# A change to a kernel

A Trainium2 kernel in raw Bass. Each change is traced through the code before it is run; then its result is given, and at the end why.

## The inputs

From the reference program:

~~~python
D_MODEL = 1024
BATCH = 1
SEQ = 512
DEPTH = 1
DEC_BATCH = 8
DEC_SEQ = 1
PAST_LEN = 4096
PAGE_SIZE = 128
MIX = D_MODEL
RET_WIDTH = MIX // 2
RET_HEADS = 4
RET_DK = RET_WIDTH // RET_HEADS
RET_DV = RET_WIDTH // RET_HEADS
RET_CHUNK = 128
CONV_WIDTH = MIX - RET_WIDTH
CONV_K = 3
IN_COLS = 4 * RET_WIDTH + 3 * CONV_WIDTH
ROPE_BASE = 10000.0
PEER_HEADS = 8
PEER_NKEYS = 128
PEER_NEXPERTS = PEER_NKEYS * PEER_NKEYS
PEER_DKEY = 256
PEER_HALF = PEER_DKEY // 2
PEER_TOPK = 16
PEER_BLOCK = 128
N_MOD = 6
EPS = 1e-6
kernel_name = "hybrid_retention_shortconv_peer_step"
_drawn_inputs = setup_inputs
def setup_inputs(seed: int = 0) -> dict:
    key = jax.random.key(seed)
    ks = jax.random.split(key, 24)
    f32 = jnp.float32
    nrm = lambda k, shape, s: jax.random.normal(k, shape, f32) * s
    D = D_MODEL
    return {
        "x_prompt": nrm(ks[0], (BATCH, SEQ, D), 1.0),
        "x_sample": nrm(ks[1], (DEC_BATCH, DEC_SEQ, D), 1.0),
        "c_prompt": nrm(ks[2], (BATCH, D), 1.0),
        "c_sample": nrm(ks[3], (DEC_BATCH, D), 1.0),
        "state_ret": nrm(ks[4], (DEPTH, DEC_BATCH, RET_HEADS, RET_DK, RET_DV), 0.5),
        "cache_conv": nrm(ks[5], (DEPTH, DEC_BATCH, CONV_K - 1, CONV_WIDTH), 1.0),
        "w_ada": nrm(ks[6], (DEPTH, D, N_MOD * D), 0.5 * D ** -0.5),
        "b_ada": nrm(ks[7], (DEPTH, N_MOD * D), 0.01),
        "g_pre1": 1.0 + nrm(ks[8], (DEPTH, D), 0.05),
        "g_post1": 1.0 + nrm(ks[9], (DEPTH, D), 0.05),
        "g_pre2": 1.0 + nrm(ks[10], (DEPTH, D), 0.05),
        "g_post2": 1.0 + nrm(ks[11], (DEPTH, D), 0.05),
        "w_in": nrm(ks[12], (DEPTH, D, IN_COLS), D ** -0.5),
        "w_out": nrm(ks[13], (DEPTH, MIX, D), MIX ** -0.5),
        "conv_w": nrm(ks[14], (DEPTH, CONV_K, CONV_WIDTH), CONV_K ** -0.5),
        "conv_b": nrm(ks[15], (DEPTH, CONV_WIDTH), 0.01),
        "w_q": nrm(ks[16], (DEPTH, D, PEER_HEADS * PEER_DKEY), D ** -0.5),
        "sub_keys": nrm(ks[17], (DEPTH, PEER_HEADS, 2, PEER_NKEYS, PEER_HALF), PEER_HALF ** -0.5),
        "u_tab": nrm(ks[18], (DEPTH, PEER_NEXPERTS, D), D ** -0.5),
        "v_tab": nrm(ks[19], (DEPTH, PEER_NEXPERTS, D), PEER_HEADS ** -0.5),
    }
def setup_inputs(seed=0):
    import zlib
    import numpy as np
    out = dict(_drawn_inputs(seed))
    spreads = {}
    factors = {'g_post2': 3.875, 'conv_b': 3.468}
    for name, (base, spread) in spreads.items():
        noise = np.random.default_rng([zlib.crc32(name.encode()), seed]).standard_normal(out[name].shape)
        drawn = base * np.exp(spread * noise) if base else spread * noise
        out[name] = __import__('jax').numpy.asarray(drawn.astype(out[name].dtype))
    for name, factor in factors.items():
        out[name] = (out[name] * factor).astype(out[name].dtype)
    return out
~~~

## The kernel

This version passes the check below. Parts that the changes do not touch are left out, as marked.

~~~python
from contextlib import ExitStack
import numpy as np
import concourse.bass as bass
from concourse import mybir
F32 = mybir.dt.float32
F32R = mybir.dt.float32r
U32 = mybir.dt.uint32
ALU = mybir.AluOpType
ACT = mybir.ActivationFunctionType
AX = mybir.AxisListType
P = 128
D = 1024
KD = D // P
SEQ = 512
NS = 8
T = SEQ + NS
TH = T // 2
RH = 4
CHUNKS = SEQ // P
CK = 3
PAST = 4096
EPS = 1e-6
WC = 256
WB = WC // P
NSLOT = 3
PH = 8
NK = 128
TOPK = 16
HK = PH * TOPK
TT = 128
EDGES = (0, 128, 256, 384, 512, T)
TILES = len(EDGES) - 1
SCATTERED = 3
ND = EDGES[SCATTERED]
TG = T - ND
GROUPS = ((128, 8), (0, 64), (64, 64))
CH = TT // 4
NCH = ND // CH
GB = 4
# ... lines 40 to 48 left out
LOWEST = -3.0e38
# ... lines 50 to 58 stand in the diff
    order += [(ADA, n) for n in range(ADA_AT[2], ADA_AT[3])]
    order += [(WQ, n) for n in range(1, 2 * PH * P // WC)]
    return order
def search_buffers(sb, stack, tag):
    def new(name, shape, dt=F32):
        return sb(stack, tag + name, shape, dt)
    return dict(us=new("us", [P, NW, KD * P]), keys=new("keys", [P, 2 * PH, NK]),
                gate=new("gate", [TT, TILES, HK]), where=new("where", [TT, TILES, HK], U32),
                row=new("row", [TT, 2, HK], U32), token=new("token", [P, 2]),
# ... lines 68 to 89 left out
        last = nc.vector.max(top[:, j, 0:8], s[:, j, :])
# ... lines 91 to 95 left out
        last = nc.vector.match_replace(s2[:, j, :], top[:, j, 0:8], s[:, j, :], LOWEST)
# ... lines 97 to 104 left out
        last = nc.vector.max(top[:, j, 8:16], s2[:, j, :])
# ... lines 106 to 110 left out
        last = nc.vector.max_index(topi[:, j, 8:16], top[:, j, 8:16], s2[:, j, :])
# ... lines 112 to 132 left out
        last = nc.vector.tensor_tensor(
            cand[:, :, AT[r]:AT[r] + m * w].rearrange("p h (a b) -> p h a b", b=w),
            both[:, 0, :, r:r + m].unsqueeze(3).to_broadcast([TT, n, m, w]),
            both[:, 1, :, 0:w].unsqueeze(2).to_broadcast([TT, n, m, w]), ALU.add)
# ... lines 137 to 140 left out
        last = nc.vector.max(best[:, j, 0:8], cand[:, j, :])
# ... lines 142 to 146 left out
        last = nc.vector.match_replace(cand2[:, j, :], best[:, j, 0:8], cand[:, j, :], LOWEST)
# ... lines 148 to 154 left out
        last = nc.vector.max(best[:, j, 8:16], cand2[:, j, :])
# ... lines 156 to 162 left out
        last = nc.vector.max_index(pos[:, j, 8:16], best[:, j, 8:16], cand2[:, j, :])
# ... lines 164 to 206 left out
        step(nc.vector.scalar_tensor_tensor(io["row"][:, i - SCATTERED, ks], pick[:, 0, :], float(NK), pick[:, 1, :], ALU.mult, ALU.add))
# ... lines 208 to 211 left out
    wide, tall, base = (T, TG, GB * ND + EDGES[i] - ND) if i >= SCATTERED else (ND, CH, i * TT * GB)
# ... lines 213 to 217 left out
    at = token[0:TT, 0:1] if i >= SCATTERED else token[0:TT, 1:2]
    nc.vector.tensor_scalar(where, flat, at, None, ALU.add).then_inc(io["pick_ok"], 1)
def build(nc, xT, cT, w_ada, b_ada, gains, w_in, w_out, w_q, keysT, utab, vtab, s0, conv_s, conv_w,
# ... lines 221 to 223 left out
    with outer:
        def sb(stack, name, shape, dt=F32, side="left"):
            return stack.enter_context(nc.sbuf_tensor(name, shape, dt, side=side))
        def sem(name):
            return outer.enter_context(nc.semaphore(name))
        x = sb(outer, "x", [P, KD, T])
        h = sb(outer, "h", [P, KD, T])
        mod = sb(outer, "mod", [P, 6 * KD, 1 + NS])
        cst = sb(outer, "cst", [P, 4, P])
        gain = sb(outer, "gain", [P, 4, KD])
        co = sb(outer, "co", [P, 4, KD, 1 + NS])
        tsm = sb(outer, "tsm", [P, KD, NS])
        rs = sb(outer, "rs", [P, T])
        ones, ident, iota = cst[:, 0, :], cst[:, 1, :], cst[:, 2, :]
        ps = outer.enter_context(nc.psum_tensor("ps", [P, 8, 512], F32))
# ... lines 239 to 242 left out
        def residual(note, await_step, m, slot, x_ok):
# ... lines 244 to 248 left out
            for k in range(KD + 1):
# ... lines 250 to 252 left out
                if k:
                    await_step(scaled[k - 1])
                    nc.vector.scalar_tensor_tensor(
                        x[:, k - 1, 0:SEQ], m[:, k - 1, 0:SEQ], co[:, slot, k - 1, 0:1], x[:, k - 1, 0:SEQ],
                        ALU.mult, ALU.add).then_inc(x_ok, 1)
# ... lines 258 to 263 stand in the diff
                  starts=starts, yT=yT, ret_p=ret_p, conv_p=conv_p, ret_s=ret_s, conv_so=conv_so,
                  gates=gates_dram, ahead=ahead_dram, cleared=[sem(f"cleared{i}") for i in range(SCATTERED)],
# ... lines 266 to 268 left out
        shared.close()
# ... lines 270 to 275 stand in the diff
        mixer_stage(nc, sem, sb, pair, halves, residual, on_chip, hh, hl, qp, io,
                    {ADA: w_ada, WIN: w_in, WOUT: w_out, WQ: w_q})
        peer_stage(nc, sem, sb, pair, halves, residual, on_chip, hh, hl, packed, qp, io)
def mixer_stage(nc, sem, sb, pair, halves, residual, on_chip, hh, hl, qp, io, w_dram):
    x, h, mod, cst, gain, co, tsm, rs, ps = on_chip
    ones, ident = cst[:, 0, :], cst[:, 1, :]
    stack = ExitStack()
    with stack:
        scr = qp[:, 0:KD, :]
        qk = qp[:, KD:2 * KD, :].rearrange("p (a h) t -> p a h t", a=2)
        mix = h
        vt = sb(stack, "vt", [P, CHUNKS, RH * P])
        vs = sb(stack, "vs", [P, RH * P])
        ext = sb(stack, "ext", [P, RH, CK - 1 + SEQ])
        exs = sb(stack, "exs", [P, RH, CK, NS])
        tg = sb(stack, "tg", [P, 4, T])
        dec = sb(stack, "dec", [P, 2, SEQ])
        kde = sb(stack, "kde", [P, RH, CHUNKS])
        pr = sb(stack, "pr", [P, CHUNKS, SEQ])
        kd = sb(stack, "kd", [P, CHUNKS, P])
        so = sb(stack, "so", [P, RH, P])
        wr = sb(stack, "wr", [P, NSLOT, KD, WC])
        wh = sb(stack, "wh", [P, 2, KD, WC], F32R)
        wl = sb(stack, "wl", [P, 2, KD, WC], F32R)
# ... lines 300 to 304 left out
        cs = sb(stack, "cs", [P, KD, 1 + NS])
        cp = sb(stack, "cp", [P, KD, 2 * (1 + NS)], F32R)
        rows = sb(stack, "rows", [2 * (1 + NS), 2, WC])
        both = sb(stack, "both", [2 * (1 + NS), 1 + NS])
        bad = sb(stack, "bad", [P, 6 * KD])
        cw = sb(stack, "cw", [P, RH, CK + 1])
# ... lines 311 to 319 stand in the diff
        stored = sem("mixer_stored")
# ... lines 321 to 323 left out
        both_ok = sem("both_ok")
        mod_mm = sem("mod_mm")
        row_ok = sem("row_ok")
        turn_mm = sem("turn_mm")
        mod_ok = sem("mod_ok")
        wh_ok = sem("wh_ok")
        wl_ok = sem("wl_ok")
        sq_ok = sem("sq_ok")
        ss_mm = sem("ss_mm")
        ms_ok = sem("ms_ok")
        rt_ok = sem("rt_ok")
        hk_ok = sem("hk_ok")
        hh_ok = sem("hh_ok")
        hl_ok = sem("hl_ok")
# ... lines 338 to 347 left out
        blank_ok = sem("blank_ok")
# ... lines 349 to 377 left out
        def read_of(m):
            for start, s in ((Q2, qp_ok), (M0, mc_ok), (B0, conv_ok), (X0, u_ok), (C0, cg_ok), (G0, g_ok),
                             (Q0, rot_mul)):
# ... lines 381 to 395 stand in the diff
                n_v += 1
                used.append((v_mm, n_v))
            else:
                n_blocks += WB
# ... lines 400 to 412 stand in the diff
            @block.sync
            def _(sp):
# ... lines 415 to 431 stand in the diff
                    sp.dma_start(dst, io[name]).then_inc(in_misc, 16)
                for n in range(NSLOT, len(order)):
                    load(n)
                    c = n - len(order) + CLEARS
                    if c == 0:
                        sp.wait_ge(blank_ok, 1)
                    if 0 <= c < CLEARS:
# ... lines 439 to 441 left out
                        sp.dma_start(io["gates"][g:g + size, :, i * wide:(i + 1) * wide]
                                     .rearrange("g p c a t -> p g (c a t)"),
# ... lines 444 to 451 stand in the diff
                    if n == len(order) - 7:
# ... lines 453 to 455 left out
                sp.wait_ge(hl_ok, SECOND + 1 + KD)
# ... lines 457 to 460 left out
            def _(pe):
                halved = [0]
                made = [0]
# ... lines 464 to 491 stand in the diff
                    n = ada[1]
# ... lines 493 to 507 stand in the diff
                        ada_turn()
                    ada_product()
                def norm_sums(k, ready, count):
                    pe.wait_ge(ready, count)
                    for a in range(2):
                        last = nc.tensor.matmul(pair(SUMS)[:, a, :], ones, mix[:, k, a * TH:(a + 1) * TH],
# ... lines 514 to 522 stand in the diff
                                                        start=(first and q == 0), stop=(final and q == 2))
                        if final:
                            last.then_inc(proj_mm, 1)
                    for n in range(n_loads):
                        s = parts()
                        side = WB if together and n == 0 else 1
                        for first in range(0, WB, side):
                            for b in range(first, first + side):
                                m = made[0] + b - first
                                if m >= RING:
# ... lines 533 to 538 stand in the diff
                                for b in range(first, first + side):
                                    block_step(s, b, made[0] + b - first, k, k == 0, k == KD - 1)
                            made[0] += side
                            if behind:
                                for b in range(first, first + side):
                                    behind(n * WB + b)
                def out_blocks(behind):
                    convolved, retained = range(RH, KD), range(RH)
                    for n in range(D // WC):
# ... lines 548 to 552 left out
                        for b, ks in turns:
# ... lines 554 to 558 left out
                                pe.wait_ge(ve_ok, RH)
# ... lines 560 to 566 stand in the diff
                                                                start=(k == RH and q == 0),
# ... lines 568 to 579 left out
                    last.then_inc(done, 1)
# ... lines 581 to 599 stand in the diff
                    for c in range(CHUNKS + 1):
# ... lines 601 to 608 stand in the diff
                blocks(8)
# ... lines 610 to 649 left out
                ada_turn()
# ... lines 651 to 657 stand in the diff
                    for a in range(2):
                        last = nc.tensor.matmul(pair(SUMS)[:, a, :], ones, mix[:, k, a * TH:(a + 1) * TH],
# ... lines 660 to 662 left out
                ada_step(first=True)
# ... lines 664 to 670 stand in the diff
                    if k == 4:
# ... lines 672 to 678 stand in the diff
                        g = j // 4
# ... lines 680 to 686 left out
                blocks(2 * PH * P // WC, lambda k: (hl_ok, SECOND + k + 2), together=True, within=turn_within,
                       behind=scores_behind)
            @block.scalar
            def _(act):
                row = [0]
                def copy_rows(count):
                    for _ in range(count):
                        n = row[0]
# ... lines 695 to 718 stand in the diff
                            copy_rows(copies)
                act.wait_ge(in_c, 16)
# ... lines 721 to 737 stand in the diff
                    if i == V_AT + 1:
                        act.wait_ge(v_mm, 2)
                        nc.scalar.activation(vt[:], ps[:, 0:CHUNKS, :], ACT.Copy).then_inc(v_ok, 1)
                        nc.scalar.activation(vs[:], ps[:, CHUNKS, :], ACT.Copy).then_inc(v_ok, 1)
# ... lines 742 to 807 left out
                for k in range(KD):
                    act.wait_ge(x1_ok, k + 1)
                    nc.scalar.activation(mix[:, k], x[:, k], ACT.Square).then_inc(sq_ok, 1)
                    if k == 0:
# ... lines 812 to 818 stand in the diff
                    act.wait_ge(proj_mm, Q2 + b + 1)
                    nc.scalar.activation(halves(qp[:, b, :]), pair((Q2 + b) % RING), ACT.Copy).then_inc(qp_ok, 1)
                    g, rest = divmod(b - 4, 4)
                    if rest == 0 and 0 <= g < EARLY_SETS // 4:
                        if g == 0:
                            act.wait_ge(hl_ok, SECOND + 1 + KD)
# ... lines 825 to 833 left out
                            .then_inc(io["ex_ok"], 1)
# ... lines 835 to 842 stand in the diff
                                            ALU.add).then_inc(rot_ok, 1)
                pool.wait_ge(in_state, 16)
# ... lines 845 to 879 left out
            def _(dve):
# ... lines 881 to 887 left out
                def link(ins):
# ... lines 889 to 896 stand in the diff
                    if part % 3 == 1:
                        link(nc.vector.scalar_tensor_tensor(co[:, slot], m, 1.0, gb, ALU.add, ALU.mult))
                    else:
                        link(nc.vector.tensor_tensor(co[:, slot], m, gb, ALU.mult))
# ... lines 901 to 919 stand in the diff
                    nc.vector.tensor_tensor(tsm[:], tsm[:], mod[:, shift * KD:(shift + 1) * KD, 1:1 + NS],
                                            ALU.add).then_inc(hk_ok, 1)
                    for k in range(KD + 2):
                        if k < KD:
                            nc.vector.scalar_tensor_tensor(h[:, k, 0:SEQ], x[:, k, 0:SEQ], co[:, slot, k, 0:1],
                                                           rs[:, 0:SEQ], ALU.mult, ALU.mult).then_inc(hk_ok, 1)
                        if k == 1:
                            dve.wait_ge(hh_ok, first_high + 1)
                            nc.vector.tensor_tensor(hl[:, :, SEQ:T], tsm[:], hh[:, :, SEQ:T].bitcast(F32),
                                                    ALU.subtract).then_inc(hl_ok, 1)
                        if k >= 2:
                            dve.wait_ge(hh_ok, first_high + k)
                            nc.vector.scalar_tensor_tensor(
                                hl[:, k - 2, 0:SEQ], h[:, k - 2, 0:SEQ], mod[:, shift * KD + k - 2, 0:1],
                                hh[:, k - 2, 0:SEQ].bitcast(F32), ALU.add, ALU.subtract).then_inc(hl_ok, 1)
                dve.wait_ge(chi_ok, 1)
                nc.vector.tensor_tensor(cp[:, :, 1 + NS:2 * (1 + NS)], cs[:], cp[:, :, 0:1 + NS].bitcast(F32),
                                        ALU.subtract).then_inc(clo_ok, 1)
# ... lines 938 to 954 stand in the diff
                    if i < V_AT:
                        for n in range(WB * i, WB * (i + 1)):
# ... lines 957 to 962 left out
                            for lo in (0, P // 2):
                                hi = P // 2 - lo
# ... lines 965 to 1052 left out
                for i in range(1, D // WC + 1):
                    low(OUT_AT + i)
                    for k in range(WB * (i - 1), WB * i):
                        if 0 < k < KD - 1:
# ... lines 1057 to 1059 left out
                            nc.vector.tensor_tensor(mix[:, 0], mix[:, 0], mix[:, k], ALU.add).then_inc(m_sum, 1)
                inverse_rms(2)
# ... lines 1062 to 1068 stand in the diff
                iota, token = cst[:, 2, :], io["token"]
# ... lines 1070 to 1097 left out
def peer_stage(nc, sem, sb, pair, halves, residual, on_chip, hh, hl, packed, qp, io):
    x, h, mod, cst, gain, co, tsm, rs, ps = on_chip
    ones, ident, iota = cst[:, 0, :], cst[:, 1, :], cst[:, 2, :]
    NH, NA, NV, NL, NG = 3, 2, 2, 3, 4
# ... lines 1102 to 1108 left out
    GCH = 8
# ... lines 1110 to 1113 left out
    FOLD_AT, FOLD_EVERY, FOLD_LAG = 24, 10, 7
# ... lines 1115 to 1127 left out
    with stack:
        search_buffers(sb, stack, "held_")
        us, keys, gate, where, row, s, s2, ex = (io[n] for n in ("us", "keys", "gate", "where", "row", "s", "s2", "ex"))
# ... lines 1131 to 1171 left out
        g_in = [sem(f"g_in{n}") for n in range(NV)]
# ... lines 1173 to 1179 stand in the diff
        fg_ok = sem("fg_ok")
# ... lines 1181 to 1201 left out
        with nc.Block() as block:
            @block.sync
            def _(sp):
                def load(m):
                    if m >= NW:
                        sp.wait_ge(ul_ok, m - NW + 1)
                    src = io["utab"][m].rearrange("p k e -> p (k e)") if m < NK else io["vtab"][:, m - NK, :]
                    sp.dma_start(us[:, m % NW], src).then_inc(w_in[m % NW], 16)
# ... lines 1210 to 1222 left out
                def coefficients(q):
                    if q == 0:
                        for i in range(SCATTERED):
                            sp.wait_ge(scattered[i], 16 * HK)
                    if q >= NV:
                        sp.wait_ge(cl_ok, (q - NV + 1) * GB)
                    for n in range(GB * q, GB * (q + 1)):
                        sp.wait_ge(*stored(n))
                    sp.dma_start(aa[:, q % NV].rearrange("p a t -> p (a t)"), rows_of_a[q][:, 0:GB * ND])\
                        .then_inc(aa_in[q % NV], 16)
                    sp.dma_start(gt[:, q % NV], io["gates"][q]).then_inc(g_in[q % NV], 16)
# ... lines 1234 to 1361 left out
                def high(m):
                    act.wait_ge(*landed(m))
                    if m >= NH:
                        act.wait_ge(w_mm, m - NH + 1)
                    nc.scalar.activation(uh[:, m % NH], raw(m), ACT.Copy).then_inc(uh_ok, 1)
# ... lines 1367 to 1422 left out
            def _(pool):
# ... lines 1424 to 1439 left out
                for r in range(-GCH, TG):
                    if r + GCH < TG:
                        at = r + GCH
# ... lines 1443 to 1449 stand in the diff
                        nc.gpsimd.indirect_dma_start(
# ... lines 1451 to 1458 left out
            def _(dve):
# ... lines 1460 to 1472 left out
                def low():
                    m = lows[0]
                    lows[0] += 1
                    dve.wait_ge(uh_ok, m + 1)
                    nc.vector.tensor_tensor(ul[:, m % NH], raw(m), uh[:, m % NH].bitcast(F32), ALU.subtract)\
                        .then_inc(ul_ok, 1)
# ... lines 1479 to 1494 left out
                def coefficients(n):
                    q, at = divmod(n, GB)
                    dve.wait_ge(aa_in[q % NV], 16 * (q // NV + 1))
                    dve.wait_ge(g_in[q % NV], 16 * (q // NV + 1))
                    c = aa[:, q % NV, at].rearrange("p (c t) -> p c t", t=CH)
                    nc.vector.tensor_tensor(c, c, gt[:, q % NV, :, at, :], ALU.mult).then_inc(c_ok, 1)
                def low_coefficients(n):
                    dve.wait_ge(ch_ok, n + 1)
                    nc.vector.tensor_tensor(cl[:, n % NL, 0:ND], aa[:, n // GB % NV, n % GB], ch[:, n % NL].bitcast(F32),
                                            ALU.subtract).then_inc(cl_ok, 1)
                def gathered():
                    r = sums[0]
# ... lines 1507 to 1513 stand in the diff
                    if r:
# ... lines 1515 to 1634 left out
    half = P // 2
# ... lines 1636 to 1669 left out
~~~

## The check

Each version is built for the chip and then run in the instruction-level simulator with its race detector on. The run must end, and the outputs must be finite and agree with the reference within bounds. A version can fail by a data race, a semaphore race, a deadlock, NaN or inf, wrong values, a read of memory that it has not written, or a refusal by the build. The simulator fills memory that was never written with NaN and refuses most reads of bytes that still belong to an earlier tile.

## Change 1, to the kernel above

~~~diff
--- before.py
+++ after.py
@@ -50,9 +50,10 @@
 ADA, WIN, WOUT, WQ = "ada", "in", "out", "q"
 ADA_AT = [part * KD // WB for part in (0, 2, 5, 6)]
 def weight_loads():
-    order = [(ADA, n) for n in range(ADA_AT[1])]
+    shift_and_scale = [part * ADA_AT[1] // 2 + n for n in range(ADA_AT[1] // 2) for part in range(2)]
+    order = [(ADA, at) for at in shift_and_scale[:5]] + [(WIN, 0)] + [(ADA, at) for at in shift_and_scale[5:]]
     for group in (0, 1, 2, 3, 5, 6, 4):
-        order += [(WIN, group * 2 + n) for n in range(2)]
+        order += [(WIN, group * 2 + n) for n in range(2) if (group, n) != (0, 0)]
     order += [(ADA, n) for n in range(ADA_AT[1], ADA_AT[2])]
     order += [(WOUT, n) for n in range(D // WC)]
     order += [(WQ, 0)]
@@ -258,6 +259,9 @@
         packed = ExitStack()
         hh = sb(packed, "hh", [P, KD, T], F32R, "right")
         hl = sb(packed, "hl", [P, KD, T], F32R, "right")
+        first = ExitStack()
+        first_high, first_low = (sb(first, name, [P, 2, KD, WC], F32R) for name in ("first_high", "first_low"))
+        first.close()
         qp = sb(outer, "qp", [P, 2 * PH, T])
         io = dict(xT=xT, cT=cT, b_ada=b_ada, gains=gains, keysT=keysT, utab=utab, vtab=vtab, s0=s0,
                   conv_s=conv_s, conv_w=conv_w, trig=trig, decay=decay, kdecay=kdecay, consts=consts,
@@ -270,6 +274,7 @@
         on_h = h[:].rearrange("p k t -> p (k t)")
         io["s"] = on_h[0:TT, 0:2 * PH * NK].rearrange("p (j n) -> p j n", n=NK)
         io["s2"] = on_h[0:TT, 2 * PH * NK:4 * PH * NK].rearrange("p (j n) -> p j n", n=NK)
+        io |= dict(first_high=first_high, first_low=first_low)
         io["w_in_ok"] = [sem(f"w_in{n}") for n in range(NW)]
         io |= {n: sem(n) for n in ("in_keys", "s_mm", "s_ok", "settled", "best_ok", "ex_ok", "pick_ok")}
         on_chip = (x, h, mod, cst, gain, co, tsm, rs, ps)
@@ -311,9 +316,27 @@
         blank = sb(stack, "blank", [P, TT * GB // 2])
         state = scr.rearrange("p a b -> p (a b)")[:, 0:NS * RH * P]\
             .rearrange("p (b h e) -> p b h e", b=NS, h=RH)
-        w_slot = [sem(f"w_slot{n}") for n in range(NSLOT)]
-        in_x, in_c, in_cst, in_trig, in_state, in_misc = (
-            sem(n) for n in ("in_x", "in_c", "in_cst", "in_trig", "in_state", "in_misc"))
+        def as_weights(buffer):
+            return buffer.rearrange("p a b -> p (a b)")[:, 0:KD * WC].rearrange("p (k c) -> p k c", k=KD)
+        EXTRA = 4
+        raw_buffers = [wr[:, n] for n in range(NSLOT)] + [as_weights(b[:]) for b in (vt, ext, tg, pr)]
+        high_buffers = [wh[:, n] for n in range(2)] + [io["first_high"][:, n] for n in range(2)]
+        low_buffers = [wl[:, n] for n in range(2)] + [io["first_low"][:, n] for n in range(2)]
+        split_buffer, split_before = (2, 3, 1, 0, 2, 3, 1), {4: 0, 5: 1, 6: 2, 7: 6, 8: 3}
+        def raw_slot(n):
+            return n if n < NSLOT + EXTRA else (n - EXTRA - NSLOT) % NSLOT
+        def raw_count(n):
+            return 1 if n < NSLOT + EXTRA else (n - EXTRA - NSLOT) // NSLOT + 2
+        def load_before(n):
+            return n - NSLOT - EXTRA if n < 2 * NSLOT + EXTRA else n - NSLOT
+        def buffer_of(i):
+            return split_buffer[i] if i < len(split_buffer) else i % 2
+        w_slot = [sem(f"w_slot{n}") for n in range(NSLOT + EXTRA)]
+        in_x = [sem(f"in_x{n}") for n in range(KD // 2)]
+        first_ts, first_hs, first_hk, first_hh, first_hl = (
+            sem(n) for n in ("first_ts", "first_hs", "first_hk", "first_hh", "first_hl"))
+        in_c, in_cst, in_trig, in_state, in_misc = (
+            sem(n) for n in ("in_c", "in_cst", "in_trig", "in_state", "in_misc"))
         v_out = sem("v_out")
         spread_in = [sem(f"spread_in{n}") for n in range(CHUNKS)]
         in_dec = [sem(f"in_dec{hd}") for hd in range(RH)]
@@ -381,15 +404,17 @@
                 if m >= start:
                     return s, m - start + 1
         ROWS_1, ROWS_2, ROWS_3 = ADA_AT[1:]
-        SPLIT_ROWS = ROWS_2
+        PAIRS = ROWS_1 // 2
         EARLY_SETS = 12
+        def is_split(row):
+            return row < ROWS_2 and row not in (0, 4)
         order = weight_loads()
         split, used, n_v, n_blocks, n_rows, rows_at = [], [], 0, 0, 0, {}
         for n, (kind, at) in enumerate(order):
             if kind == ADA:
                 rows_at[n] = n_rows
                 n_rows += 1
-                if n_rows > SPLIT_ROWS:
+                if not is_split(n_rows - 1):
                     continue
                 used.append((mod_mm, n_rows))
             elif kind == WIN and at // 2 == 2:
@@ -400,13 +425,13 @@
                 used.append((proj_mm, n_blocks))
             split.append(n)
         N_IN, V_AT = 14, 4
-        IN_AT = ROWS_1
+        FIRST_IN, IN_AT = 3, ROWS_1 - 2
         HEADS_AT = IN_AT + N_IN
         OUT_AT = HEADS_AT + ROWS_2 - ROWS_1
         Q_AT = OUT_AT + D // WC
-        MIXED = 1 + KD
+        MIXED = 0
         SECOND = MIXED + RH
-        ADA_BANKS = (((0, 1), 2, 0), ((7,), 7, WC), ((3,), 2, 0))
+        ADA_BANKS = (((4, 5), 6, 0), ((7,), 7, WC), ((3,), 2, 0))
         def ada_part(n):
             return 0 if n < ROWS_1 else 1 if n < ROWS_2 else 2
         with nc.Block() as block:
@@ -415,17 +440,17 @@
                 sp.dma_start(cs[:], io["cT"]).then_inc(in_c, 16)
                 def load(n):
                     kind, at = order[n]
-                    if n >= NSLOT:
-                        last = n - NSLOT
+                    if n >= NSLOT + EXTRA:
+                        last = load_before(n)
                         if last in split:
                             sp.wait_ge(wl_ok, split.index(last) + 1)
                         else:
                             sp.wait_ge(mod_mm, rows_at[last] + 1)
-                    sp.dma_start(wr[:, n % NSLOT], w_dram[kind][at]).then_inc(w_slot[n % NSLOT], 16)
-                load(0)
-                sp.dma_start(x[:], io["xT"]).then_inc(in_x, 16)
+                    sp.dma_start(raw_buffers[raw_slot(n)], w_dram[kind][at]).then_inc(w_slot[raw_slot(n)], 16)
                 sp.dma_start(cst[:], io["consts"]).then_inc(in_cst, 16)
-                for n in range(1, NSLOT):
+                for n in range(KD // 2):
+                    sp.dma_start(x[:, 2 * n:2 * n + 2], io["xT"][:, 2 * n:2 * n + 2]).then_inc(in_x[n], 16)
+                for n in range(NSLOT):
                     load(n)
                 for dst, name in ((bad[:], "b_ada"), (gain[:], "gains"), (cw[:], "conv_w"),
                                   (exs[:, :, 0:CK - 1, :], "conv_s"), (kde[:], "kdecay")):
@@ -444,8 +469,10 @@
                                      blank[:].unsqueeze(1).to_broadcast([P, size, TT * GB // 2]))\
                             .then_inc(io["cleared"][i // 2], 16)
                     if n == ROWS_1 + 2:
+                        sp.wait_ge(wl_ok, FIRST_IN + 1)
                         sp.dma_start(tg[:], io["trig"]).then_inc(in_trig, 16)
                     if n == ROWS_1 + 6:
+                        sp.wait_ge(mod_mm, ROWS_1)
                         for hd in range(2):
                             sp.dma_start(dec[:, hd, :], io["decay"][hd]).then_inc(in_dec[hd], 16)
                         sp.dma_start(state, io["s0"]).then_inc(in_state, 16)
@@ -464,28 +491,28 @@
                 ada = [0, 0]
                 def weights(r):
                     n = next(at for at, row in rows_at.items() if row == r)
-                    pe.wait_ge(w_slot[n % NSLOT], 16 * (n // NSLOT + 1))
-                    return n % NSLOT
+                    pe.wait_ge(w_slot[raw_slot(n)], 16 * raw_count(n))
+                    return raw_slot(n)
                 def parts():
                     i = halved[0]
                     halved[0] += 1
                     pe.wait_ge(wl_ok, i + 1)
-                    return i % 2
+                    return high_buffers[buffer_of(i)], low_buffers[buffer_of(i)]
                 def ada_product():
                     n = ada[0]
                     ada[0] += 1
                     banks = ADA_BANKS[ada_part(n)][0]
                     out = ps[0:2 * (1 + NS), banks[n % len(banks)], 0:WC]
-                    if n < SPLIT_ROWS:
-                        s = parts()
+                    if is_split(n):
+                        hi, lo = parts()
                         for k in range(KD):
-                            for w in (wh, wl):
-                                last = nc.tensor.matmul(out, cp[:, k, :], w[:, s, k, :],
-                                                        start=(k == 0 and w is wh), stop=(k == KD - 1 and w is wl))
+                            for w in (hi, lo):
+                                last = nc.tensor.matmul(out, cp[:, k, :], w[:, k, :],
+                                                        start=(k == 0 and w is hi), stop=(k == KD - 1 and w is lo))
                     else:
-                        s = weights(n)
+                        w = raw_buffers[weights(n)]
                         for k in range(KD):
-                            last = nc.tensor.matmul(out[0:1 + NS], cs[:, k, :], wr[:, s, k, :],
+                            last = nc.tensor.matmul(out[0:1 + NS], cs[:, k, :], w[:, k, :],
                                                     start=(k == 0), stop=(k == KD - 1))
                     last.then_inc(mod_mm, 1)
                 def ada_turn():
@@ -493,15 +520,20 @@
                     ada[1] += 1
                     part = ada_part(n)
                     bank, col = ADA_BANKS[part][1:]
+                    first = n - ADA_AT[part]
+                    if part == 0:
+                        bank, first = bank + n // 2 % 2, n % 2
+                        if n % 2 == 0:
+                            pe.wait_ge(*((mod_ok, n // 2 - 1) if n >= 4 else (ms_ok, 1)))
                     pe.wait_ge(row_ok, n + 1)
                     for b in range(WB):
-                        at = col + ((n - ADA_AT[part]) * WB + b) * (1 + NS)
+                        at = col + (first * WB + b) * (1 + NS)
                         turned, made_rows = ps[:, bank, at:at + 1 + NS], rows[:, n % 2, b * P:(b + 1) * P]
-                        if n < SPLIT_ROWS:
+                        if is_split(n):
                             last = nc.tensor.matmul(turned, made_rows, both[:], start=True, stop=True)
                         else:
                             last = nc.tensor.transpose(turned, made_rows[0:1 + NS], ident[0:1 + NS, 0:1 + NS])
-                    if n + 1 in ADA_AT:
+                    if n + 1 in ADA_AT or (part == 0 and n % 2):
                         last.then_inc(turn_mm, 1)
                 def ada_step(first=False):
                     if not first:
@@ -514,9 +546,9 @@
                                                 start=(k == 0), stop=(k == KD - 1))
                     if k == KD - 1:
                         last.then_inc(ss_mm, 1)
-                def blocks(n_loads, each_k=None, together=False, within=None, behind=None):
+                def blocks(n_loads, each_k=None, together=False, ahead=None, within=None, behind=None):
                     def block_step(s, b, m, k, first, final):
-                        hi, lo = (w[:, s, k, b * P:(b + 1) * P] for w in (wh, wl))
+                        hi, lo = (w[:, k, b * P:(b + 1) * P] for w in s)
                         for q, (w, r) in enumerate(((hi, hl), (hi, hh), (lo, hh))):
                             for a in range(2):
                                 last = nc.tensor.matmul(pair(m % RING)[:, a, :], w, r[:, k, a * TH:(a + 1) * TH],
@@ -533,6 +565,8 @@
                                     pe.wait_ge(*read_of(m - RING))
                             for k in range(KD):
                                 if each_k and n == first == 0:
+                                    if ahead:
+                                        ahead(k)
                                     pe.wait_ge(*each_k(k))
                                     if within:
                                         within(k)
@@ -560,7 +594,7 @@
                             for k in ks:
                                 if n == b == 0:
                                     pe.wait_ge(*((hd_ok, 1) if k >= RH else (hl_ok, MIXED + k + 1)))
-                                hi, lo = (w[:, s, k, b * P:(b + 1) * P] for w in (wh, wl))
+                                hi, lo = (w[:, k, b * P:(b + 1) * P] for w in s)
                                 for q, (w, r) in enumerate(((hi, hl), (hi, hh), (lo, hh))):
                                     for a in range(2):
                                         last = nc.tensor.matmul(out[:, a, :], w, r[:, k, a * TH:(a + 1) * TH],
@@ -581,19 +615,26 @@
                 def variance_sums(hd):
                     pe.wait_ge(oq_ok, hd + 1)
                     sums_over_head(t1, va_mm)
+                pe.wait_ge(in_cst, 16)
+                for k in range(KD):
+                    norm_sums(k, sq_ok, 1 + k // 2)
                 pe.wait_ge(clo_ok, 1)
-                for n in range(ROWS_1):
-                    ada_product()
-                    if n == 0:
-                        pe.wait_ge(both_ok, 1)
-                    else:
+                pe.wait_ge(both_ok, 1)
+                ada_product()
+                ada_turn()
+                ada_product()
+                for _ in range(3):
+                    ada_step()
+                ada_turn()
+                def modulation_ahead(k):
+                    if k == 1:
+                        for _ in range(3):
+                            ada_product()
+                            ada_turn()
+                    if k == 2:
                         ada_turn()
-                    if n == 3:
-                        for k in range(KD):
-                            norm_sums(k, sq_ok, 1)
-                ada_turn()
-                pe.wait_ge(mod_ok, 1)
-                blocks(4, lambda k: (hl_ok, k + 2), together=True)
+                blocks(4, lambda k: (first_hl, k + k // 2 + 2), together=True, ahead=modulation_ahead)
+                pe.wait_ge(mod_ok, PAIRS)
                 all_read()
                 for half in range(2):
                     s = parts()
@@ -601,8 +642,8 @@
                         first = min(c * P, T - P)
                         for k in range(KD):
                             hi, lo = (r[:, k, first:first + P] for r in (hh, hl))
-                            for q, (w, r) in enumerate(((hi, wl), (hi, wh), (lo, wh))):
-                                last = nc.tensor.matmul(ps[:, c, half * WC:(half + 1) * WC], w, r[:, s, k, :],
+                            for q, (w, r) in enumerate(((hi, s[1]), (hi, s[0]), (lo, s[0]))):
+                                last = nc.tensor.matmul(ps[:, c, half * WC:(half + 1) * WC], w, r[:, k, :],
                                                         start=(k == 0 and q == 0), stop=(k == KD - 1 and q == 2))
                     last.then_inc(v_mm, 1)
                 pe.wait_ge(v_ok, 2)
@@ -651,7 +692,7 @@
                 def behind(b):
                     if b == 1:
                         pe.wait_ge(st_ok, RH)
-                        pe.wait_ge(mod_ok, 2)
+                        pe.wait_ge(mod_ok, PAIRS + 1)
                 out_blocks(behind)
                 for at, (sem_of, count, k) in enumerate(((m_sum, KD - 2, 0), (m_ok, KD, KD - 1))):
                     pe.wait_ge(sem_of, count)
@@ -664,7 +705,7 @@
                 ada_step()
                 pe.wait_ge(ms_ok, 2)
                 for k in range(KD):
-                    norm_sums(k, sq_ok, k + 2)
+                    norm_sums(k, sq_ok, KD // 2 + k + 1)
                 ada_step()
                 ada_step()
                 def turn_within(k):
@@ -672,7 +713,7 @@
                         ada_turn()
                 def scores_behind(b):
                     if b == 1:
-                        pe.wait_ge(mod_ok, 3)
+                        pe.wait_ge(mod_ok, PAIRS + 2)
                     for j in range(0 if b == 2 else b - 1, min(b, EARLY_SETS)) if b >= 2 else ():
                         if j == 0:
                             pe.wait_ge(io["in_keys"], 16)
@@ -695,24 +736,32 @@
                         row[0] += 1
                         banks = ADA_BANKS[ada_part(n)][0]
                         act.wait_ge(mod_mm, n + 1)
-                        some = slice(0, (2 if n < SPLIT_ROWS else 1) * (1 + NS))
+                        some = slice(0, (2 if is_split(n) else 1) * (1 + NS))
                         nc.scalar.activation(rows[some, n % 2, :], ps[some, banks[n % len(banks)], 0:WC], ACT.Copy)\
                             .then_inc(row_ok, 1)
                 def high(i):
                     n = split[i]
-                    act.wait_ge(w_slot[n % NSLOT], 16 * (n // NSLOT + 1))
-                    if i >= 2:
-                        act.wait_ge(*used[i - 2])
-                    nc.scalar.activation(wh[:, i % 2], wr[:, n % NSLOT], ACT.Copy).then_inc(wh_ok, 1)
+                    act.wait_ge(w_slot[raw_slot(n)], 16 * raw_count(n))
+                    if i >= 4:
+                        act.wait_ge(*used[split_before.get(i, i - 2)])
+                    nc.scalar.activation(high_buffers[buffer_of(i)], raw_buffers[raw_slot(n)], ACT.Copy)\
+                        .then_inc(wh_ok, 1)
                 def root(n):
                     act.wait_ge(ms_ok, n)
                     nc.scalar.activation(rs[:], rs[:], ACT.Sqrt).then_inc(rt_ok, 1)
-                def high_h(n, shift, copies=0):
-                    base = (n - 1) * (1 + KD)
-                    act.wait_ge(hk_ok, base + 1)
+                def high_samples(pair_at):
+                    act.wait_ge(first_ts, pair_at + 1)
+                    some = slice(2 * pair_at, 2 * pair_at + 2)
+                    nc.scalar.activation(hh[:, some, SEQ:T], tsm[:, some], ACT.Copy).then_inc(first_hs, 1)
+                def high_prompt(k):
+                    act.wait_ge(first_hk, k + 1)
+                    nc.scalar.activation(hh[:, k, 0:SEQ], h[:, k, 0:SEQ], ACT.Identity, bias=mod[:, k, 0:1])\
+                        .then_inc(first_hh, 1)
+                def high_h(shift, copies=0):
+                    act.wait_ge(hk_ok, 1)
                     nc.scalar.activation(hh[:, :, SEQ:T], tsm[:], ACT.Copy).then_inc(hh_ok, 1)
                     for k in range(KD):
-                        act.wait_ge(hk_ok, base + k + 2)
+                        act.wait_ge(hk_ok, k + 2)
                         nc.scalar.activation(hh[:, k, 0:SEQ], h[:, k, 0:SEQ], ACT.Identity,
                                              bias=mod[:, shift * KD + k, 0:1]).then_inc(hh_ok, 1)
                         if k == 1:
@@ -721,17 +770,36 @@
                 nc.scalar.activation(cs[:], cs[:], ACT.Silu).then_inc(silu_c, 1)
                 act.wait_ge(silu_c, 1)
                 nc.scalar.activation(cp[:, :, 0:1 + NS], cs[:], ACT.Copy).then_inc(chi_ok, 1)
+                for n in range(KD // 2):
+                    act.wait_ge(in_x[n], 16)
+                    nc.scalar.activation(mix[:, 2 * n:2 * n + 2], x[:, 2 * n:2 * n + 2], ACT.Square)\
+                        .then_inc(sq_ok, 1)
+                root(1)
                 high(0)
-                act.wait_ge(in_x, 16)
-                nc.scalar.activation(mix[:], x[:], ACT.Square).then_inc(sq_ok, 1)
-                for i in range(1, ROWS_1):
-                    high(i)
-                    copy_rows(1)
-                    if i == ROWS_1 - 2:
-                        root(1)
-                high(IN_AT)
                 copy_rows(1)
-                high_h(1, 0)
+                high(1)
+                high(2)
+                copy_rows(2)
+                high(FIRST_IN)
+                act.wait_ge(in_misc, 16 * 5)
+                high_samples(0)
+                copy_rows(1)
+                high_prompt(0)
+                high(4)
+                high_prompt(1)
+                high(5)
+                copy_rows(1)
+                high(6)
+                high_samples(1)
+                copy_rows(2)
+                high_prompt(2)
+                high_samples(2)
+                copy_rows(1)
+                for k in (3, 4, 5):
+                    high_prompt(k)
+                high_samples(3)
+                for k in (6, 7):
+                    high_prompt(k)
                 for i in range(N_IN):
                     if i + 1 < N_IN:
                         high(IN_AT + i + 1)
@@ -812,7 +880,7 @@
                         copy_rows(1)
                 root(3)
                 copy_rows(1)
-                high_h(2, 3, copies=1)
+                high_h(3, copies=1)
                 for b in range(2 * PH):
                     if b % WB == 0 and Q_AT + b // WB + 1 < len(split):
                         high(Q_AT + b // WB + 1)
@@ -835,8 +903,9 @@
                 act.wait_ge(qp_ok, 2 * PH)
             @block.gpsimd
             def _(pool):
+                nc.gpsimd.memset(blank[:], 0.0).then_inc(blank_ok, 1)
+                pool.wait_ge(mod_mm, 5)
                 nc.gpsimd.memset(ext[:, :, 0:CK - 1], 0.0).then_inc(zero_ok, 1)
-                nc.gpsimd.memset(blank[:], 0.0).then_inc(blank_ok, 1)
                 for n in range(2 * RH):
                     pool.wait_ge(rot_mul, n + 1)
                     nc.gpsimd.tensor_tensor(qk[:, n // RH, n % RH, :], mix[:, n % 2, :], mix[:, 2 + n % 2, :],
@@ -889,8 +958,9 @@
                     await_step(note(ins))
                 def low(i):
                     dve.wait_ge(wh_ok, i + 1)
-                    nc.vector.tensor_tensor(wl[:, i % 2], wr[:, split[i] % NSLOT], wh[:, i % 2].bitcast(F32),
-                                            ALU.subtract).then_inc(wl_ok, 1)
+                    b = buffer_of(i)
+                    nc.vector.tensor_tensor(low_buffers[b], raw_buffers[raw_slot(split[i])],
+                                            high_buffers[b].bitcast(F32), ALU.subtract).then_inc(wl_ok, 1)
                 def coefficients(slot, part, g):
                     m = mod[:, part * KD:(part + 1) * KD, :]
                     gb = gain[:, g, :].unsqueeze(2).to_broadcast([P, KD, 1 + NS])
@@ -901,19 +971,47 @@
                 def mod_part(part):
                     lo, hi = ADA_AT[part] * WB, ADA_AT[part + 1] * WB
                     bank, col = ADA_BANKS[part][1:]
-                    dve.wait_ge(turn_mm, part + 1)
+                    dve.wait_ge(turn_mm, PAIRS + part)
                     sums = ps[:, bank, col:col + (hi - lo) * (1 + NS)].rearrange("p (b s) -> p b s", s=1 + NS)
                     nc.vector.tensor_tensor(mod[:, lo:hi, :], sums,
                                             bad[:, lo:hi].unsqueeze(2).to_broadcast([P, hi - lo, 1 + NS]), ALU.add)\
                         .then_inc(mod_ok, 1)
-                    dve.wait_ge(mod_ok, part + 1)
+                    dve.wait_ge(mod_ok, PAIRS + part)
                 def inverse_rms(n):
                     dve.wait_ge(ss_mm, n)
                     nc.vector.tensor_scalar(halves(rs[:]), pair(SUMS), 1.0 / D, EPS, ALU.mult, ALU.add)\
                         .then_inc(ms_ok, 1)
                     dve.wait_ge(rt_ok, n)
                     link(nc.vector.reciprocal(rs[:], rs[:]))
-                def modulated(n, slot, shift, first_high):
+                def mod_pair(p):
+                    two = slice(2 * p, 2 * p + 2)
+                    dve.wait_ge(turn_mm, p + 1)
+                    sums = ps[:, 6 + p % 2, 0:4 * (1 + NS)].rearrange("p (c k s) -> p c k s", c=2, k=2)
+                    made = mod[:, 0:2 * KD].rearrange("p (c k) s -> p c k s", c=2)[:, :, two]
+                    bias = bad[:, 0:2 * KD].rearrange("p (c k) -> p c k", c=2)[:, :, two]
+                    nc.vector.tensor_tensor(made, sums, bias.unsqueeze(3).to_broadcast([P, 2, 2, 1 + NS]), ALU.add)\
+                        .then_inc(mod_ok, 1)
+                    dve.wait_ge(mod_ok, p + 1)
+                    link(nc.vector.scalar_tensor_tensor(
+                        co[:, 0, two], mod[:, KD + 2 * p:KD + 2 * p + 2], 1.0,
+                        gain[:, 0, two].unsqueeze(2).to_broadcast([P, 2, 1 + NS]), ALU.add, ALU.mult))
+                    link(nc.vector.tensor_tensor(tsm[:, two], tsm[:, two], co[:, 0, two, 1:1 + NS], ALU.mult))
+                    nc.vector.tensor_tensor(tsm[:, two], tsm[:, two], mod[:, two, 1:1 + NS], ALU.add)\
+                        .then_inc(first_ts, 1)
+                def scaled_row(k):
+                    nc.vector.scalar_tensor_tensor(h[:, k, 0:SEQ], x[:, k, 0:SEQ], co[:, 0, k, 0:1], rs[:, 0:SEQ],
+                                                   ALU.mult, ALU.mult).then_inc(first_hk, 1)
+                def low_samples(p):
+                    two = slice(2 * p, 2 * p + 2)
+                    dve.wait_ge(first_hs, p + 1)
+                    nc.vector.tensor_tensor(hl[:, two, SEQ:T], tsm[:, two], hh[:, two, SEQ:T].bitcast(F32),
+                                            ALU.subtract).then_inc(first_hl, 1)
+                def low_prompt(k):
+                    dve.wait_ge(first_hh, k + 1)
+                    nc.vector.scalar_tensor_tensor(hl[:, k, 0:SEQ], h[:, k, 0:SEQ], mod[:, k, 0:1],
+                                                   hh[:, k, 0:SEQ].bitcast(F32), ALU.add, ALU.subtract)\
+                        .then_inc(first_hl, 1)
+                def modulated(slot, shift, first_high):
                     rs_of_samples = rs[:, SEQ:T].unsqueeze(1).to_broadcast([P, KD, NS])
                     link(nc.vector.tensor_tensor(tsm[:], x[:, :, SEQ:T], rs_of_samples, ALU.mult))
                     link(nc.vector.tensor_tensor(tsm[:], tsm[:], co[:, slot, :, 1:1 + NS], ALU.mult))
@@ -938,17 +1036,42 @@
                 dve.wait_ge(in_cst, 16)
                 nc.vector.tensor_tensor(both[:], ident[0:2 * (1 + NS), 0:1 + NS],
                                         ident[0:2 * (1 + NS), 1 + NS:2 * (1 + NS)], ALU.add).then_inc(both_ok, 1)
-                for i in range(ROWS_1 - 1):
+                inverse_rms(1)
+                for i in range(3):
                     low(i)
-                inverse_rms(1)
-                low(ROWS_1 - 1)
-                low(IN_AT)
                 dve.wait_ge(in_misc, 16 * 5)
-                mod_part(0)
-                coefficients(0, 1, 0)
-                modulated(1, 0, 0, 0)
+                link(nc.vector.tensor_tensor(tsm[:], x[:, :, SEQ:T],
+                                             rs[:, SEQ:T].unsqueeze(1).to_broadcast([P, KD, NS]), ALU.mult))
+                mod_pair(0)
+                scaled_row(0)
+                scaled_row(1)
+                low(FIRST_IN)
+                low_samples(0)
+                low_prompt(0)
+                low(4)
+                mod_pair(1)
+                low(5)
+                low(6)
+                scaled_row(2)
+                low_prompt(1)
+                scaled_row(3)
+                low_samples(1)
+                low_prompt(2)
+                mod_pair(2)
+                scaled_row(4)
+                low_prompt(3)
+                scaled_row(5)
+                low_samples(2)
+                low_prompt(4)
+                mod_pair(3)
+                scaled_row(6)
+                low_prompt(5)
+                scaled_row(7)
+                low_samples(3)
+                low_prompt(6)
+                low_prompt(7)
                 dve.wait_ge(in_trig, 16)
-                dve.wait_ge(hl_ok, 1 + KD)
+                dve.wait_ge(first_hl, PAIRS + KD)
                 for i in range(N_IN):
                     if i + 1 < N_IN:
                         low(IN_AT + i + 1)
@@ -1062,7 +1185,7 @@
                 dve.wait_ge(mc_ok, KD)
                 residual(note, await_step, scr, 1, x1_ok)
                 inverse_rms(3)
-                modulated(2, 2, 3, SECOND)
+                modulated(2, 3, SECOND)
                 mod_part(2)
                 coefficients(3, 5, 3)
                 dve.wait_ge(hl_ok, SECOND + 1 + KD)
@@ -1173,7 +1296,7 @@
         c_ok = sem("c_ok")
         ch_ok = sem("ch_ok")
         cl_ok = sem("cl_ok")
-        ag_in = [sem(f"ag_in{n}") for n in range(TG // GCH)]
+        ag_in = [sem(f"ag_in{n}") for n in range(4)]
         packed_out, packed_in = sem("packed_out"), sem("packed_in")
         fold_in, fold_ok, chosen_ok = sem("fold_in"), sem("fold_ok"), sem("chosen_ok")
         vg_in = [sem(f"vg_in{n}") for n in range(NG)]
@@ -1443,7 +1566,7 @@
                         nc.gpsimd.indirect_dma_start(
                             out=ag[:, at:at + 1], out_offset=None, in_=words,
                             in_offset=bass.IndirectOffsetOnAxis(ap=packed_choice[:, 0, at:at + 1].bitcast(U32), axis=0))\
-                            .then_inc(ag_in[at // GCH], 16)
+                            .then_inc(ag_in[at // GCH % 4], 16)
                     if r >= 0:
                         if r >= NG:
                             pool.wait_ge(fg_ok, r - NG + 1)
@@ -1507,7 +1630,7 @@
                     sums[0] += 1
                     if r % GCH == 0:
                         part = slice(r, r + GCH)
-                        dve.wait_ge(ag_in[r // GCH], 16 * GCH)
+                        dve.wait_ge(ag_in[r // GCH % 4], 16 * GCH * (r // GCH // 4 + 1))
                         step(nc.vector.tensor_tensor(ag[:, part], ag[:, part], packed_choice[:, 2, part], ALU.mult))
                         await_step(done[0])
                     dve.wait_ge(vg_in[r % NG], 16 * (r // NG + 1))
~~~

### Trace

**Step 1. The hunks, in order.**
- `weight_loads`: shift and scale ADA loads interleave, and WIN 0 moves in after five of them.
- `first_high`, `first_low`: F32R [P,2,8,256], allocated and closed just before `qp`, so `qp` lies over them. `io` carries both.
- Mixer setup: `raw_buffers` adds views of `vt`, `ext`, `tg`, `pr`. There are four split buffers, new slot helpers, seven `w_slot`, four `in_x` and the `first_*` semaphores.
- Constants: `is_split`, `PAIRS`, `FIRST_IN`, `IN_AT`, `MIXED`, and `ADA_BANKS[0]` = banks 4,5 with turns in 6,7.
- SP: `load` uses the new slots, `x` comes in four DMAs, and waits are added before `tg` and before `dec`/`state`.
- PE: `weights`, `parts`, `ada_product`, `ada_turn`, `blocks(ahead=)`, a new opening, and `modulation_ahead`.
- ACT and DVE: first-norm work is unrolled per pair and per row. Pool: memsets reordered, with a wait on `mod_mm` 5.
- Peer: `ag_in` shrinks to four semaphores.

**Step 2. Load order and split indices.** `ADA_AT` = [0, 8, 20, 24], so ROWS_1=8 and PAIRS=4. `shift_and_scale` = 0,4,1,5,2,6,3,7. Loads n0..n4 are rows 0..4, n5 is WIN 0, n6..n8 are rows 5..7, and n9 is WIN 1. Rows 0 and 4 are not split, so `split` begins n1, n2, n3, n5, n6, n7, n8, n9. WIN 0 is index 3 = FIRST_IN. WIN 1 is index 7 = IN_AT+1 with IN_AT = 6. HEADS_AT = 20 is row 8. The indices agree.

**Step 3. Are the split buffers overwritten too soon?** `split_buffer` is 2,3,1,0,2,3,1, and index 7 then gives 7%2=1, index 8 gives 0, index 9 gives 1. The previous users of 4,5,6,7,8 are 0,1,2,6,3, exactly `split_before`. Index 9 waits on `used[7]`, also buffer 1. Indices 0 to 3 are four distinct buffers. Closed by `act.wait_ge(*used[split_before.get(i, i - 2)])`.

**Step 4. Raw slots.** n<7 takes slot n. n7, n8, n9 take slots 0, 1, 2 with `load_before` 0, 1, 2 and `raw_count` 2. n10 takes slot 0 after n7, with count 3. `load(7)` waits `mod_mm` 1 (row 0), and `load(8)` waits `wl_ok` 1. The views need 2048 elements: `vt` and `pr` have 2048, `ext` 2056, `tg` 2080. `ext` holds row 4, and `pool.wait_ge(mod_mm, 5)` orders its memset. `tg` holds WIN 0, and `sp.wait_ge(wl_ok, FIRST_IN + 1)` orders the trig load after `low(3)`. Later writers of `pr` are in omitted lines.

**Step 5. Do the `qp` bytes collide with `first_high`/`first_low`?** The two take 32768 bytes per partition and `qp` 33280. Buffers 2 and 3 are last used by rows 5 and 6. `state` lies in `qp`, and its DMA follows `sp.wait_ge(mod_mm, ROWS_1)`, thus after both products.

**Step 6. PE opening, counting products and turns.** `ada = [0, 0]` counts products and turns. The lines are `ada_product()`, `ada_turn()`, `ada_product()`, three `ada_step()`, then `ada_turn()`. Since `ada_step` without `first` runs `ada_turn()` then `ada_product()`, the order is:
- product 0, turn 0, product 1;
- turn 1, product 2; turn 2, product 3; turn 3, product 4;
- turn 4.

This leaves `ada` = [5, 5]. `modulation_ahead(1)` runs `ada_product()` and `ada_turn()` three times: product 5, turn 5, product 6, turn 6, product 7, turn 7. Now `ada` = [8, 8]. `modulation_ahead(2)` then calls `ada_turn()` once more, with n = 8. Question: can turn 8 be satisfied there?

**Step 7. What turn 8 waits for.** `ada_part(8)` is 1, so the part-0 branch is skipped, and `pe.wait_ge(row_ok, n + 1)` demands `row_ok` 9. Only `copy_rows` increments `row_ok`, and for row 8 it first does `act.wait_ge(mod_mm, 9)`. The ninth `mod_mm` comes only from a ninth `ada_product` on PE, which lies after this point in PE's program: the `blocks` loop is at its first load, k=2. ACT's own opening copies 1+2+1+1+2+1 = 8 rows, so `row_ok` stops at 8. PE waits on ACT, and ACT's row 8 waits on PE. This is a cycle on every schedule.

**Step 8. Does execution reach turn 8, or stop earlier?** Norm sums need `sq_ok` 1..4 from the four squares. `ss_mm` feeds `inverse_rms(1)`, and `root(1)` answers it. Row 0 is copied after `high(0)`; turn 0 passes with `ms_ok` 1 and `row_ok` 1. Rows 1 and 2 are copied after `high(2)`. Turn 1 gives `turn_mm` 1, so `mod_pair(0)` runs. `high_samples(0)` follows `first_ts` 1, and row 3 is copied.

Turn 3 gives `turn_mm` 2. Turn 4 needs row 4, copied after `high_prompt(0)`, `high(4)`, `high_prompt(1)`, `high(5)`; these need `first_hk` 2, `mod_mm` 2 and 3, and `load(7)`, all available. Its `mod_ok` 1 is met by `mod_pair(0)`.

At k=0 `first_hl` 2 is met by `low_samples(0)` and `low_prompt(0)`. At k=1 products 5, 6, 7 use split indices 4, 5, 6, after `parts()` gave WIN 0 index 3. Rows 5 and 6 follow `high_samples(1)`, which needs `mod_pair(1)` and turn 3. Row 7 follows `high_samples(2)`, which needs `mod_pair(2)` and turn 5. Each is reachable, so PE arrives at k=2 and stops there.

**Step 9. Is there an earlier race or bank conflict?** Products alternate banks 4 and 5. Product n follows turn n-1, whose `row_ok` n shows that row n-2 was copied out. Turns use bank 6 for pairs 0 and 2, bank 7 for pairs 1 and 3; n=4 waits `mod_ok` 1, n=6 waits `mod_ok` 2, so each bank is read before reuse. `rows[:, n % 2]` is rewritten only after `mod_mm` n+1, and product n was issued after turn n-2; the Trainium skill's TensorE page says matmuls complete in program order. Nothing earlier shows.

**Step 10. The rest, briefly.** `ag_in`: 136/8 = 17 groups over four semaphores, with gathers running eight rows ahead, so at most two neighbouring groups are open and the wait 16·8·(group//4+1) fits. `MIXED` = 0 and `SECOND` = 4 fit the removal of the first norm's `hl_ok` increments. Neither is reached.

**Step 11. Weighing.** Slots, buffers and aliases close. The turn count does not: nine turns against eight products, the ninth waiting on a row that PE itself produces only later. ACT then sits at split index 8, which waits `proj_mm` 2. The forecast is a deadlock at the `ada_turn()` under `if k == 2`, certain on every schedule.

Verdict before the run: it deadlocks (chance of passing: 3 in 100).

### Result

The version deadlocked.

~~~text
DeadlockException: Deadlock detected!
simulate(): machine quiescent with 60 timeline(s) still parked — deadlock:
  core 0 I-3612: parked on SemWait { wait: SyncWait { sync_type: semaphore, id: 166, ant_name: Some("proj_mm"), wait_mode: sem_ge_imm, wait_value: Some(2), wait_reg: None }, receive_overhead_ns: 8 }
  core 0 I-3956: parked on SemWait { wait: SyncWait { sync_type: semaphore, id: 167, ant_name: Some("rot_mul"), wait_mode: sem_ge_imm, wait_value: Some(1), wait_reg: None }, receive_overhead_ns: 35 }
  core 0 I-399: parked on SemWait { wait: SyncWait { sync_type: semaphore, id: 152, ant_name: Some("row_ok"), wait_mode: sem_ge_imm, wait_value: Some(9), wait_reg: None }, receive_overhead_ns: 29 }
[cut]
~~~

## Trying a fix

Steps 6 and 7 found it: parked I-399 wants `row_ok` 9, and I-3612's `proj_mm` 2 is ACT stuck behind PE. Exactly one turn must go; dropping the opening's last `ada_turn()` keeps the `k == 2` one, so turns lag products as `modulation_ahead` expects.

~~~diff
--- before.py
+++ after.py
@@ -626,5 +626,4 @@
                 for _ in range(3):
                     ada_step()
-                ada_turn()
                 def modulation_ahead(k):
                     if k == 1:
~~~

The opening now ends with five products and four turns. At `k == 1` products 5, 6, 7 interleave with turns 4, 5, 6, and turn 7 at `k == 2` waits for `row_ok` 8, which ACT's eight copies supply. Banks 4 and 5 and `rows` are still free before reuse, since product n follows turn n-2. The remaining risk is a race hidden behind the deadlock, such as a later writer of the borrowed buffers in left-out lines; it seems small. Chance of passing: 88 in 100.

The patched version passed the check.

The patched version passes, which confirms that one turn fewer lets PE leave the opening; it was not run on a chip. The patch cures the fault and keeps every product, adding no wait. Turns 4 to 6 each move one place later against the products; turn 7 still follows product 7, but moves from `k == 1` to `k == 2`. Deleting the `ada_turn()` under `if k == 2:` would also balance the count, but no run tested that. Placing the `proj_mm` 2 wait on ACT is likely, since lines before `high(8)` are left out.

## Why change 1 failed

The rule is that each engine runs its program in order: a wait whose count depends on an instruction later in the same engine's program cannot be met. It comes from the code's own in-order waits. Before the change, the loop over `ROWS_1` ran one product per pass and a turn on each pass but the first, and a single trailing `ada_turn()` closed the count at eight and eight.

A chip would likewise hang (not run): the Trainium skill's page on debugging hangs lists unsatisfiable semaphore waits as a cause.

The trace in hindsight. Steps 6 and 7 decided it: they count eight products against a ninth turn and predict the wait that the message prints. Step 11's side prediction, split index 8 waiting for `proj_mm` 2, fits the message, though the message names neither the engine nor the split index.

The result settles step 8's doubt whether PE reaches k=2. Step 4 left later writers of `pr` to omitted lines, and the ACT lines between `high(7)` and `high(8)` are omitted as well. The failing run stopped before the gathers of step 10; the patched version keeps those lines and passes the check.

To carry over. When a software-pipelined prologue is reordered, write out the producer and consumer counters call by call, including each helper's inner order, and check that no consumer index reaches a producer issued later on the same queue.
